# A change to a kernel

A Trainium2 kernel in raw Bass for eight cores. Each change is traced through the code before it is run; then its result is given, and at the end why.

## The inputs

From the reference program:

~~~python
D_MODEL = 1024
BATCH = 2
SEQ = 16384
DEPTH = 2
DEC_BATCH = 8
DEC_SEQ = 16
PAST_LEN = 1024
CHUNK = 64
WINDOW = 128
N_WIN_CHUNKS = WINDOW // CHUNK
HEAD_DIM = 64
N_Q_HEADS = 8
N_KV_HEADS = 2
GROUP = N_Q_HEADS // N_KV_HEADS
ATTN_WIDTH = N_Q_HEADS * HEAD_DIM
KV_WIDTH = N_KV_HEADS * HEAD_DIM
POOL_WINDOWS = (2, 4, 8, 16)
N_POOL_GROUPS = 4
POOL_WIDTH = 512
POOL_GROUP_DIM = POOL_WIDTH // N_POOL_GROUPS
POOL_MAXW = max(POOL_WINDOWS)
POOL_HIST = POOL_MAXW - 1
N_BRANCHES = 2
IN_WIDTH = ATTN_WIDTH + 2 * KV_WIDTH + POOL_WIDTH + N_BRANCHES * D_MODEL
D_FF = 2816
CONV_WIDTH = 3
CONV_HIST = CONV_WIDTH - 1
EPS = 1e-6
NEG_INF = -1e30
kernel_name = "hybrid_streaming_swa_pool_convffn_step"
def setup_inputs(seed: int = 0) -> dict:
    key = jax.random.key(seed)
    ks = jax.random.split(key, 24)
    def nrm(k, shape, scale):
        return jax.random.normal(k, shape, jnp.float32) * scale
    return {
        'x_prompt': nrm(ks[0], (BATCH, SEQ, D_MODEL), 1.0),
        'x_sample': nrm(ks[1], (DEC_BATCH, DEC_SEQ, D_MODEL), 1.0),
        'cache_k': nrm(ks[2], (DEPTH, DEC_BATCH, WINDOW, N_KV_HEADS, HEAD_DIM), 1.0),
        'cache_v': nrm(ks[3], (DEPTH, DEC_BATCH, WINDOW, N_KV_HEADS, HEAD_DIM), 1.0),
        'state_pool': nrm(ks[4], (DEPTH, DEC_BATCH, POOL_HIST, POOL_WIDTH), 1.0),
        'state_conv': nrm(ks[5], (DEPTH, DEC_BATCH, CONV_HIST, 2 * D_FF), 1.0),
        'norm_mix': 1.0 + nrm(ks[6], (DEPTH, D_MODEL), 0.05),
        'w_in': nrm(ks[7], (DEPTH, D_MODEL, IN_WIDTH), D_MODEL ** -0.5),
        'q_norm': 1.0 + nrm(ks[8], (DEPTH, HEAD_DIM), 0.05),
        'k_norm': 1.0 + nrm(ks[9], (DEPTH, HEAD_DIM), 0.05),
        'sinks': nrm(ks[10], (DEPTH, N_Q_HEADS), 1.0),
        'w_pool': nrm(ks[11], (DEPTH, N_POOL_GROUPS, POOL_GROUP_DIM, POOL_GROUP_DIM), POOL_GROUP_DIM ** -0.5),
        'pool_scale': 1.0 + nrm(ks[12], (DEPTH, POOL_WIDTH), 0.05),
        'w_br_attn': nrm(ks[13], (DEPTH, ATTN_WIDTH, D_MODEL), ATTN_WIDTH ** -0.5),
        'w_br_pool': nrm(ks[14], (DEPTH, POOL_WIDTH, D_MODEL), POOL_WIDTH ** -0.5),
        'gate_bias': nrm(ks[15], (DEPTH, N_BRANCHES, D_MODEL), 0.01),
        'w_out': nrm(ks[16], (DEPTH, D_MODEL, D_MODEL), D_MODEL ** -0.5),
        'norm_ffn': 1.0 + nrm(ks[17], (DEPTH, D_MODEL), 0.05),
        'w_up': nrm(ks[18], (DEPTH, D_MODEL, 2 * D_FF), D_MODEL ** -0.5),
        'conv_w': nrm(ks[19], (DEPTH, CONV_WIDTH, 2 * D_FF), CONV_WIDTH ** -0.5),
        'conv_b': nrm(ks[20], (DEPTH, 2 * D_FF), 0.01),
        'w_down': nrm(ks[21], (DEPTH, D_FF, D_MODEL), D_FF ** -0.5),
    }
~~~

## The kernel

This version passes the check below. Parts that the changes do not touch are left out, as marked.

~~~python
from contextlib import ExitStack
import numpy as np
import concourse.bass as bass
import concourse.mybir as mybir
from concourse.bass_utils import run_bass_kernel_spmd
F32 = mybir.dt.float32
BF16 = mybir.dt.bfloat16
ACTF = mybir.ActivationFunctionType
ALU = mybir.AluOpType
NCORES = 8
D = 1024
KT = 8
OWN = 4096
HALO = 384
TS = 16
TP = HALO + OWN
TT = TP + TS
EPS = 1e-6
DFF = 2816
NCH = 44
NJ = 22
PVL = 222
NXS = 4
NFG = 9
FW = 480
N0 = HALO + TS
NE = 194 + TS
MIX_UNITS = [("kv", 2048), ("q", 4096), ("pin", 4096), ("eg0", 4096), ("eg1", 4096), ("eg2", 4096), ("eg3", 4096),
             ("bra", 4096), ("brp", 4096), ("out0", 4096), ("out1", 4096)]
FFN_UNITS = [(f"up{f}", 4096) for f in range(11)] + [(f"dn{u}", 4096 if u < 5 else 2048) for u in range(6)]
UNITS = MIX_UNITS + FFN_UNITS
SIZE = dict(UNITS)
NU = len(UNITS)
UIDX = {n: i for i, (n, _) in enumerate(UNITS)}
OFF_G = [0, 8]
OFF_GB = 16
OFF_PS = 32
OFF_CW = [36, 80, 124]
OFF_CB = 168
OFF_GQ = 212
OFF_GK = 213
OFF_SK = 214
class Banks:
    def __init__(self, n=8):
        self.n = n
        self.clock = 0
        self.rel = {b: b - n for b in range(n)}
        self.busy = set()
        self.old = {}
    def get(self):
        b = min((b for b in range(self.n) if b not in self.busy), key=lambda x: self.rel[x])
        self.busy.add(b)
        return b
    def pair(self):
        c = [b for b in range(0, self.n, 2) if b not in self.busy and b + 1 not in self.busy]
        if not c:
            c = [b for b in range(self.n - 1) if b not in self.busy and b + 1 not in self.busy]
        b = min(c, key=lambda x: max(self.rel[x], self.rel[x + 1]))
        self.busy |= {b, b + 1}
        return b
    def put(self, *bs):
        for b in bs:
            self.clock += 1
            self.busy.discard(b)
            self.rel[b] = self.clock
# ... lines 66 to 76 left out
    g.N, g.PE, g.samp = N0, HALO, HALO
# ... lines 78 to 81 left out
    g.tiles = [0, 128, 256]
# ... lines 83 to 88 left out
        g.N = g.PE = 384 if l == 1 and i == 1 else 512
        g.C0, g.lead0, g.samp = 0, 0, None
        g.nsegs = g.rsegs = [(0, g.N, t)]
        g.tiles = list(range(0, g.N, 128))
# ... lines 93 to 107 left out
        g.samp = i == 0
# ... lines 109 to 123 left out
    def __init__(self):
        self.n = 0
        self.ends = {}
    def take(self, ended_by, slot=None):
        if slot is None:
            slot = self.n % NXS
            self.n += 1
        prev = self.ends.get(slot)
        self.ends[slot] = (f"xs{slot}", ended_by) if ended_by[0] == "st" else ("dve_xn", ended_by)
        return slot, prev
def order_of_work(mg, fg, nm):
    sl = Slots()
    out = []
    add = out.append
    ncast = [0]
    def cast():
        if ncast[0] < len(CASTS):
            add(("cast", ncast[0]))
            ncast[0] += 1
    def load(J, p, slot=None):
        J.slot[p], prev = sl.take((J.k, 2 * p + 1), slot)
        add(("load", J, p, prev))
    def rload(g, p, slot=None):
        g.slot[p], prev = sl.take(("st", g.k, p), slot)
        add(("rload", g, p, prev))
    def loads(J):
        for p in range(4):
            load(J, p)
    def scales(J):
        add(("root", J))
        for p in range(4):
            add(("scale", J, p))
    def projections(G, pooled=True):
        parts = [[("qk", G, "k"), ("sq", G, "k")]]
        for j in range(4):
            parts.append(([("pin", G, 3 - j), ("win", G, 3 - j)] if pooled else []) + [("qk", G, j), ("rms", G, "k" if j == 0 else j - 1), ("sq", G, j)]
                         + ([("dT", G, 4 - j)] if pooled and j else []))
        vs = list(range(len(G.tiles))) + (["s"] if G.samp else [])
        parts.append([("v", G, t) for t in vs[:2]])
        parts.append([("rms", G, 3)] + [("v", G, t) for t in vs[2:]] + ([("dT", G, 0)] if pooled else [])
                     + ([("pins", G)] if G.samp else []) + [("state", G)])
        return parts
    def att(G):
        n = len(G.att)
        steps = [[] for _ in range(2 * n + 1)]
        for a in range(n):
            steps[2 * a].append(("S", G, a))
            steps[2 * a + 1].append(("PV", G, a))
            steps[2 * a + 2].insert(0, ("T", G, a))
        return steps
    def att_close(*Gs):
        A = [(G, a) for G in Gs for a in range(len(G.att))]
        steps = []
        for i in range(len(A) + 2):
            steps.append(([("T",) + A[i - 2]] if 0 <= i - 2 < len(A) else []) + ([("PV",) + A[i - 1]] if 0 <= i - 1 < len(A) else [])
                         + ([("S",) + A[i]] if i < len(A) else []))
        return steps
    def mixer(l, i, steps):
        G, last = mg[l][i], i == 8
        job = nm[l, "f", 0] if last else nm[l, "m", i + 2] if 1 <= i <= 6 else None
        steps = list(steps)
        if last:
            for n in ("up0", "up1", "up2"):
                add(("wload", l, n))
        if job is not None:
            loads(job)
        for m in range(KT):
            add(("E", G, m))
            if steps:
                out.extend(steps.pop(0))
            if m in (1, 3, 5) and 1 <= i <= 7:
                cast()
            if job is not None:
                if 1 <= m <= 4:
                    add(("stat", job, m - 1))
                if m == 5:
                    add(("fold2", job))
                if m == 6:
                    add(("fold3", job))
            if last and m in (1, 3, 5):
                add(("wload", l, f"up{(m + 5) // 2}"))
                add(("wload", l, f"up{(m + 11) // 2}"))
        if last:
            add(("wload", l, "up9"))
            add(("wload", l, "up10"))
        if job is not None:
            scales(job)
        for p in range(4):
            rload(G, p)
        add(("F", G, 0, 0))
        while steps:
            out.extend(steps.pop(0))
        add(("F", G, 0, 1))
        for c in range(4):
            add(("Fx", G, c))
        add(("F", G, 1, 0))
        for c in range(4, 8):
            add(("Fx", G, c))
    def ffn_up(l, g, mid):
        for j in range(NJ):
            add(("up", g, j, 0))
            add(("up", g, j, 1))
            if j > 0:
                add(("gelu", g, j - 1))
            mid(j)
        add(("gelu", g, NJ - 1))
        if g.last or g.samp:
            add(("cstate", g))
# ... lines 232 to 247 left out
    def head():
        G0, G1, G2 = mg[0][0:3]
        n0, n1, n2 = (nm[0, "m", i] for i in range(3))
        for p in range(4):
            add(("x2k", n0, p))
        scales(n0)
        out.extend([("qk", G0, "k"), ("sq", G0, "k")])
        out.extend([("v", G0, t) for t in (0, 1, 2, "s")])
        add(("rms", G0, "k"))
        for p in range(4):
            add(("x2k", n1, p))
        scales(n1)
        add(("xe", G0))
        out.extend([("qk", G1, "k"), ("sq", G1, "k"), ("v", G1, 0), ("v", G1, 1), ("rms", G1, "k"), ("v", G1, 2), ("v", G1, 3)])
        for p in range(4):
            load(n2, p)
        for j in (3, 2, 1, 0):
            out.extend([("pin", G0, j), ("win", G0, j)])
        for j in (3, 2, 1):
            add(("pin", G1, j))
        for p in range(4):
            add(("stat", n2, p))
            add(("dT", G0, 3 - p))
        add(("pins", G0))
        add(("state", G0))
        for j in range(4):
            out.extend([("qk", G0, j), ("rms", G0, j - 1) if j else ("wpt", 0), ("sq", G0, j)])
        add(("rms", G0, 3))
        add(("fold2", n2))
        steps = att_close(G0)
        for j in range(4):
            out.extend([("qk", G1, j)] + ([("rms", G1, j - 1)] if j else []) + [("sq", G1, j)])
            if j == 0:
                add(("fold3", n2))
            if j in (1, 3):
                out.extend(steps.pop(0))
            add(("win", G1, 3 - j))
            add(("dT", G1, 3 - j))
            if j == 2:
                add(("pin", G1, 0))
                scales(n2)
        add(("rms", G1, 3))
        out.extend([("qk", G2, "k"), ("sq", G2, "k")])
        for j in range(4):
            out.extend([("pin", G2, 3 - j), ("win", G2, 3 - j), ("qk", G2, j), ("rms", G2, "k" if j == 0 else j - 1), ("sq", G2, j)])
            if j:
                add(("dT", G2, 4 - j))
            if steps:
                out.extend(steps.pop(0))
        out.extend([("v", G2, 0), ("v", G2, 1), ("rms", G2, 3), ("v", G2, 2), ("v", G2, 3), ("dT", G2, 0)])
        for g in range(4):
            add(("fold", 0, g))
    def change():
        g = fg[0][8]
        G0, G1, G2 = mg[1][0:3]
        n0, n1, n2 = (nm[1, "m", i] for i in range(3))
# ... lines 304 to 338 left out
        load(n2, 3, 3)
        for c in range(4):
            add(("dnx", g, c))
        for p in projections(G0):
            out.extend(p)
        add(("xe", G0))
        for p in range(4):
            if p < 3:
                add(("pin", G1, 3 - p))
            add(("stat", n2, p))
        add(("wpt", 1))
        steps = att_close(G0, G1)
# ... lines 351 to 373 left out
        for f in range(4):
            add(("fold", 1, f))
    for l in range(2):
        if l == 0:
            head()
        for i in range(9):
            steps = []
            if i < 8 and (i > 0 or l == 0):
                steps = att(mg[l][i + 1])
            mixer(l, i, steps)
            if 1 <= i <= 6:
                for p in projections(mg[l][i + 2]):
# ... lines 386 to 409 left out
CASTS = [(0, n) for n, _ in FFN_UNITS] + [(1, n) for n, _ in UNITS]
BASE = 16512
END = 229344
def build(marks, final):
    nc = bass.Bass("TRN2", target_bir_lowering=False)
    def din(name, shape, dt=F32):
        return nc.dram_tensor(name, list(shape), dt, kind="ExternalInput").ap()
    def dout(name, shape, dt=F32):
        return nc.dram_tensor(name, list(shape), dt, kind="ExternalOutput").ap()
# ... lines 419 to 443 left out
    xm = [nc.dram_tensor(f"xm{l}", [KT, 128, TT], F32, kind="Internal").ap() for l in range(2)]
    x1 = nc.dram_tensor("x1", [KT, 128, TT], F32, kind="Internal").ap()
    wb = nc.dram_tensor("wb", [2 * NU, 128, 4096], BF16, kind="Internal").ap()
    with ExitStack() as es:
        off = {}
        def tile(name, shape, dt, at_):
            n = (int(np.prod(shape[1:])) * (4 if dt == F32 else 2) + 31) // 32 * 32
            off[name] = (at_, at_ + n)
            assert at_ + n <= END, name
            return nc.alloc_sbuf_tensor_at(name, list(shape), dt, offset=at_)
        top = [BASE]
        def sb(name, shape, dt):
            t = tile(name, shape, dt, top[0])
            top[0] = off[name][1]
            return t
# ... lines 459 to 474 left out
        nhl = sb("nhl", [128, 2, 512], BF16)
        sqx = [sb(f"sqx{i}", [128, 512], F32) for i in range(3)]
# ... lines 477 to 479 left out
        def mixw(n):
            wt[n] = sb("w_" + n, [128, SIZE[n]], BF16)
# ... lines 482 to 488 left out
        PT = [sb(f"PT{i}", [128, 2, 1024], BF16) for i in range(2)]
        pinb = [sb(f"pinb{i}", [128, 528], F32) for i in range(3)]
        win = [sb(f"win{i}", [128, 528], F32) for i in range(2)]
# ... lines 492 to 494 left out
        wpt = sb("wpt_s", [128, 512], BF16)
# ... lines 496 to 526 left out
        M = off["mixT"][0]
        onesf = tile("onesf", [128, 128], F32, off["aT0"][0])
        srt = [tile(f"srt{i}", [128, 512], F32, off[f"tg0{i}"][0]) for i in range(2)]
        sq = [tile(f"sq{i}", [128, 512], BF16, off[f"tg1{i}"][0]) for i in range(2)]
# ... lines 531 to 546 left out
        psb = es.enter_context(nc.psum_tensor("psb", [128, 8, 512], F32))
        def pvc(l, o, n=1):
            return pv[:, l * PVL + o: l * PVL + o + n]
        def wv(n, k):
            return wt[n][:, 0:SIZE[n]].rearrange("p (k c) -> p k c", k=k)
        mg = [mixer_groups(l) for l in range(2)]
        fg = [ffn_groups(l) for l in range(2)]
        xn, aT, dT = [xn0, xn1], [aT0, aT1], [dT0, dT1]
# ... lines 555 to 586 left out
        for l in range(2):
            for g in mg[l]:
                J = nm[l, "m", g.i] = Norm()
# ... lines 590 to 592 left out
            for g in fg[l]:
                J = nm[l, "f", g.i] = Norm()
# ... lines 595 to 597 left out
        for (l, kind, i), J in nm.items():
            J.src = ("xT" if l == 0 else "x1") if kind == "m" else f"xm{l}"
            J.A, J.B = min(s[0] for s in J.segs), max(s[1] for s in J.segs)
            J.slot = {}
        AG = order_of_work(mg, fg, nm)
        dram = {"xT": xT, "x1": x1, "xm0": xm[0], "xm1": xm[1]}
        def stored_by(src, t, n):
            if src == "xT":
                return []
            gs, segs = (mg[int(src[2])], "rsegs") if src[1] == "m" else (fg[0], "osegs")
            return [g for g in gs for (a, b, u) in (g.rsegs if segs == "rsegs" else g.osegs) if u < t + n and t < u + b - a]
        def rows(x, p, t, n):
            return x[2 * p:2 * p + 2, :, t:t + n].rearrange("k p t -> p k t")
        sems, value, bank = {}, {}, {}
        def sem(name):
            if name not in sems:
                sems[name] = es.enter_context(nc.semaphore(name))
            return sems[name]
        def up(name, key, n=1):
            value[name] = value.get(name, 0) + n
            marks[name, key] = value[name]
            return sem(name), n
        def at(name, key):
            assert not final or (name, key) in marks, (name, key)
            return sem(name), marks.get((name, key), 0)
        sq_turn = {it[1:]: i for i, it in enumerate([it for it in AG if it[0] == "sq"])}
        sq_at = list(sq_turn)
# ... lines 625 to 630 left out
        def span_of(G, c):
            return 0 if c == "k" else G.C0
        def flat(G):
            return G.i < 3
        PB = Banks()
        def pe(e):
            def take(key, *ended):
                b = PB.get()
                bank[key] = b
                old = PB.old.get(b)
                PB.old[b] = ended
                return b, old
            e.wait_ge(*at("dve_const", 0))
            for it in AG:
                k, G = it[0], it[1]
                if k == "x2k":
# ... lines 647 to 652 left out
                    for h in range(2):
                        kk = 2 * p + h
                        e.wait_ge(*at("dve_x2" if h else "act_x2", (J.k, kk)))
                        e.matmul(out=psb[:, b, J.A:J.B], lhsT=onesf[:, :], rhs=sqx[kk % 3][:, J.A:J.B],
                                 start=kk == 0, stop=kk == 7).then_inc(*up("pe_x2", (J.k, kk)))
                elif k == "root" and G.keep is None:
# ... lines 659 to 662 left out
                    e.matmul(out=psb[:, b, G.A:G.B], lhsT=ones[:, :], rhs=nhl[:, 0, G.A:G.B],
                             start=True, stop=True).then_inc(*up("pe_norm", G.k))
                elif k == "scale" and it[2] == 3:
                    PB.put(bank["n", G.k])
                elif k == "qk":
# ... lines 668 to 672 left out
                        e.wait_ge(*at(*old))
                    if G.first and c in ("k", 0):
                        e.wait_ge(*at(f"w{G.l}_{n}", G.l))
                    for kk in range(KT):
                        if c == "k":
                            e.wait_ge(*at("dve_xn", (G.k, kk)))
                        ins = e.matmul(out=psb[:, b, a:G.N], lhsT=w[:, kk, col:col + 128], rhs=G.X[:, kk, a:G.N],
                                       start=kk == 0, stop=kk == KT - 1)
                    ins.then_inc(*up("pe_qk", (G.k, c)))
                elif k == "rms":
# ... lines 683 to 688 left out
                    e.matmul(out=psb[:, b, a:G.N], lhsT=bones[:, :], rhs=sq[s][:, a:G.N],
                             start=True, stop=True).then_inc(*up("pe_rms", (G.k, c)))
                    PB.put(b)
                    PB.put(bank["qk", G.k, c])
# ... lines 693 to 704 left out
                elif k == "pin":
# ... lines 706 to 714 left out
                    for kk in range(KT):
                        ins = e.matmul(out=psb[:, b, a:G.N], lhsT=w[:, kk, j * 128:(j + 1) * 128], rhs=G.X[:, kk, a:G.N],
                                       start=kk == 0, stop=kk == KT - 1)
                    ins.then_inc(*up("pe_pin", (G.k, j)))
                    if flat(G):
                        PB.put(b)
# ... lines 721 to 743 left out
                elif k == "PV":
# ... lines 745 to 753 left out
                    if a == 0:
                        e.wait_ge(*at("dve_v", (G.k, "s" if G.samp else len(G.tiles) - 1)))
                        if G.i < 2:
                            e.wait_ge(*at("pool_ones", G.l))
# ... lines 758 to 795 left out
                elif k == "E":
# ... lines 797 to 814 left out
                    for a in (1, 0):
# ... lines 816 to 826 left out
                        if m == 0 and a == 0:
                            e.wait_ge(*at("dve_aT", (G.k, len(G.att) - 1)))
                            if G.i == 0:
                                e.wait_ge(*at(f"w{G.l}_bra", G.l))
# ... lines 831 to 893 left out
        def act(e):
# ... lines 895 to 901 left out
            for it in AG:
                k, G = it[0], it[1]
                if k == "x2k":
# ... lines 905 to 911 left out
                    e.activation(out=sqx[kk % 3][:, J.A:J.B], in_=xst[J.keep][:, kk, J.A:J.B],
                                 func=ACTF.Square).then_inc(*up("act_x2", (J.k, kk)))
                    before = ("pe_x2", (J.k, 7))
                elif k == "stat":
                    J, p = it[1:]
                    s = J.slot[p]
                    if p == 0:
                        e.wait_ge(*at(*before))
                    before = ("pool_hl", (J.k, "sub"))
                    e.wait_ge(*at(f"xs{s}", ("ld", J.k, p)))
                    if J.zero is not None:
                        e.wait_ge(*at("pool_zero", (J.k, p)))
                    for h in range(2):
                        kk = 2 * p + h
                        if kk >= 3:
                            e.wait_ge(*at("pool_x2", (J.k, kk - 2)))
                        b = 0 if kk == 0 else 1 + kk % 2
                        e.activation(out=sqx[b][:, J.A:J.B], in_=xs[s][:, h, J.A:J.B],
                                     func=ACTF.Square).then_inc(*up("act_x2", (J.k, kk)))
                elif k == "fold2":
                    e.wait_ge(*at("pool_x2", (G.k, 7)))
                    for h in range(2):
                        e.activation(out=sqx[1][64 - h * 64:128 - h * 64, G.A:G.B], in_=sqx[0][h * 64:64 + h * 64, G.A:G.B],
                                     func=ACTF.Copy).then_inc(*up("act_fold", (G.k, h)))
                elif k == "fold3":
                    e.wait_ge(*at("pool_hl", (G.k, "sub")))
                    e.activation(out=nhl[0:64, 0, G.A:G.B], in_=nhl[0:64, 1, G.A:G.B],
                                 func=ACTF.Copy).then_inc(*up("act_hl", G.k))
                elif k == "root":
                    o = psb[:, bank["n", G.k], G.A:G.B]
                    if G.keep is None:
                        e.wait_ge(*at("pe_norm", G.k))
                    else:
                        e.wait_ge(*at("pe_x2", (G.k, 7)))
# ... lines 946 to 948 left out
                elif k == "sq":
                    c = it[2]
                    a, n = span_of(G, c), sq_turn[G, c]
                    if c == "k" and G.i >= 3:
                        e.wait_ge(*at("dve_mix", (mg[G.l][G.i - 2].k, 7)))
                    if G.l == 1 and G.first and c == "k":
                        e.wait_ge(*at("pool_mul", ("0f8", NJ - 3)))
                        e.wait_ge(*at("dve_mul", ("0f8", NJ - 1)))
                    e.wait_ge(*at("pe_qk", (G.k, c)))
                    e.activation(out=sq[n % 2][:, a:G.N], in_=psb[:, bank["qk", G.k, c], a:G.N],
                                 func=ACTF.Square).then_inc(*up("act_sq", (G.k, c)))
                elif k == "rms":
                    c = it[2]
                    a, n = span_of(G, c), sq_turn[G, c]
                    if n >= 2:
                        e.wait_ge(*at("dve_qk", (sq_at[n - 2][0].k, sq_at[n - 2][1])))
                    e.wait_ge(*at("pe_rms", (G.k, c)))
                    r = srt[n % 2][:, a:G.N]
                    e.activation(out=r, in_=psb[:, bank["rms", G.k, c], a:G.N], func=ACTF.Ln, bias=epst[:, 0:1],
# ... lines 968 to 970 left out
                elif k == "pin":
# ... lines 972 to 974 left out
                    if n >= 3:
                        P, pj = pin_at[n - 3]
                        e.wait_ge(*at("dve_dT", (P.k, pj)))
                        e.wait_ge(*at("pool_ph", (P.k, pj)))
                    e.wait_ge(*at("pe_pin", (G.k, j)))
                    if G.own:
                        e.activation(out=pb[:, 16:16 + G.N], in_=psb[:, b, 0:G.N], func=ACTF.Copy).then_inc(*up("act_pin", (G.k, j)))
# ... lines 982 to 1005 left out
                elif k == "E":
# ... lines 1007 to 1010 left out
                    if m == 0 and G.i + 1 < 9:
                        e.wait_ge(*at("dve_qk", (mg[G.l][max(2, G.i + 1)].k, 3)))
                    if n >= 2:
                        P, pm = mix_at[n - 2]
# ... lines 1015 to 1042 left out
                elif k == "wload":
                    l, n = it[1:]
                    i = l * NU + UIDX[n]
                    if n == "up0":
                        e.wait_ge(*at("pe_out", (mg[l][7].k, 7)))
                        e.wait_ge(*at("dve_res", (mg[l][7].k, 7)))
                        e.wait_ge(*at("pool_ph", (mg[l][8].k, 0)))
                        for st in ("st_kp", "st_ph", "st_kn", "st_pss"):
                            e.wait_ge(*at(st, l))
                        e.wait_ge(*at("st_o32", (mg[l][8].k, 3)))
                    elif n == "up9":
                        e.wait_ge(*at("dve_mix", (mg[l][8].k, 7)))
                    elif n == "dn0":
                        e.wait_ge(*at("pe_out", (mg[l][8].k, 7)))
                    elif n in ("kv", "q", "pin"):
                        e.wait_ge(*at("pe_up", ("0f8", {"kv": 1, "q": 3, "pin": 5}[n], 1)))
                    elif n == "eg0":
                        e.wait_ge(*at("dve_xn", (mg[1][2].k, 3)))
                    elif n == "brp":
                        e.wait_ge(*at("pe_dn", ("0f8", 7)))
# ... lines 1063 to 1067 left out
                    e.wait_ge(*at("dve_dn", (G.k, m)))
                    e.dma_start(out=yT_o[m, :, G.t0 - HALO:G.t0 - HALO + G.n], in_=xs[G.slot[p]][:, 1, 0:G.n]).then_inc(
                        *up("y_act", m, 16))
        def dve(e):
            e.memset(onesf[:], 1.0 / D)
            e.memset(epst[:], EPS)
            e.memset(ones[:], 1.0 / D)
# ... lines 1075 to 1079 left out
            for it in AG:
                k, G = it[0], it[1]
                if k == "x2k":
# ... lines 1083 to 1089 left out
                    x = xst[J.keep][:, kk, J.A:J.B]
                    e.tensor_tensor(out=sqx[kk % 3][:, J.A:J.B], in0=x, in1=x, op=ALU.mult).then_inc(*up("dve_x2", (J.k, kk)))
                elif k == "scale":
                    J, p = it[1:]
                    if p == 0:
                        if J.k == "1m1":
                            e.wait_ge(*at("pe_up", ("0f8", 7, 1)))
                        if J.lead0:
                            e.memset(J.dst[:, :, 0:J.lead0], 0.0)
                        e.wait_ge(*at("act_root", J.k))
                    X, o = (xs[J.slot[p]], 0) if J.keep is None else (xst[J.keep], 2 * p)
                    for h in range(2):
                        kk = 2 * p + h
                        e.scalar_tensor_tensor(out=J.dst[:, kk, J.A:J.B], in0=X[:, o + h, J.A:J.B], scalar=pvc(J.l, OFF_G[J.ni] + kk),
                                               in1=psb[:, bank["n", J.k], J.A:J.B], op0=ALU.mult, op1=ALU.mult).then_inc(
                            *up("dve_xn", (J.k, kk)))
                elif k == "xe":
                    e.wait_ge(*at("dve_xn", (G.k, 7)))
                    e.tensor_copy(out=xE[:, :, 0:G.N - G.C0], in_=G.X[:, :, G.C0:G.N]).then_inc(*up("dve_xe", G.k))
                elif k == "rms":
                    c = it[2]
                    r, b = srt[sq_turn[G, c] % 2], bank["qk", G.k, c]
                    if c == "k" and G.i >= 3:
                        P = mg[G.l][G.i - 1]
                        e.wait_ge(*at("pe_s", (P.k, len(P.att) - 1, 1)))
                    if c == "k" and G.l == 1 and (G.samp or G.last):
                        e.wait_ge(*at("st_kn" if G.samp else "st_kp", 0))
# ... lines 1117 to 1127 left out
                elif k == "v":
# ... lines 1129 to 1131 left out
                    if t == 0 and G.i >= 3:
                        P = mg[G.l][G.i - 1]
                        e.wait_ge(*at("pe_pv", (P.k, len(P.att) - 1)))
                    if t == "s" or (G.last and t == 3):
                        if (G.l, t) != (0, "s"):
                            e.wait_ge(*at("st_o32", (G0_.k, "s") if G.l == 0 else (GL.k, 3) if t == "s" else (mg[1][0].k, "s")))
                        e.wait_ge(*at("pe_v", (G.k, t)))
                        e.tensor_copy(out=o32[0:n, :], in_=src)
# ... lines 1140 to 1208 left out
                elif k == "PV":
                    a = it[2]
                    n, pi, b = G.att[a][1], att_turn[G, a] % 2, bank["pv", G.k, a]
                    O = psb[0:n, b:b + 2, 0:260].rearrange("p g (h e) -> p g h e", h=4)
# ... lines 1213 to 1224 left out
                elif k == "T":
# ... lines 1226 to 1228 left out
                    e.wait_ge(*at("pe_t", (G.k, a)))
                    e.tensor_copy(out=G.eA[:, :, col - G.off:col - G.off + n], in_=o[:, 0:4, 0:n]).then_inc(*up("dve_aT", (G.k, a)))
                elif k == "fold":
                    l, f = it[1:]
# ... lines 1233 to 1257 left out
                elif k == "up":
# ... lines 1259 to 1261 left out
                    b = bank["up", G.k, j, h]
                    e.wait_ge(*at("act_st" if G.last or G.samp else "act_ev", (G.k, j, h)))
                    e.scalar_tensor_tensor(out=u, in0=psb[:, b, 1:1 + G.NN], scalar=pvc(G.l, OFF_CW[1] + c), in1=u,
                                           op0=ALU.mult, op1=ALU.add).then_inc(*up("dve_tap1", (G.k, j, h)))
# ... lines 1266 to 1299 left out
        for (G, j) in pin_at:
            win_first[G, j] = 1 - z
            z = win_last[G, j] = (1 - z + j) % 2
        def first_load(e, n, parts=1):
            h = SIZE[n] // parts
            for i in range(parts):
                e.dma_start(out=wt[n][:, i * h:(i + 1) * h], in_=wun[UIDX[n], :, i * h:(i + 1) * h]).then_inc(*up("w0_" + n, 0, 16))
        def pool(e):
# ... lines 1308 to 1316 left out
            first_load(e, "pin", 2)
            e.wait_ge(*at("xs1", ("ld", mg[0][2].k, 1)))
            first_load(e, "q", 2)
            e.dma_start(out=ident[:], in_=ident_d).then_inc(*up("c_ident", 0, 16))
            e.dma_start(out=kcache[:], in_=ckT_d[0]).then_inc(*up("kcache", 0, 16))
            e.dma_start(out=Vcache[:, :, 0:64], in_=cv_d[0]).then_inc(*up("Vcache", 0, 16))
            for n in ("brp", "eg0", "bra", "eg1", "eg2", "eg3"):
                first_load(e, n)
            e.wait_ge(*at("dve_xn", (mg[0][1].k, 7)))
            first_load(e, "out0")
            for it in AG:
# ... lines 1328 to 1330 left out
                    if prev:
                        e.wait_ge(*at(*prev))
                    e.memset(xs[J.slot[p]][:, :, J.zero[0]:J.zero[1]], 0.0).then_inc(*up("pool_zero", (J.k, p)))
                elif k == "stat":
                    J, p = it[1:]
                    for h in range(2):
                        kk = 2 * p + h
                        if kk == 0:
                            continue
                        e.wait_ge(*at("act_x2", (J.k, kk)))
                        if kk > 1:
                            e.wait_ge(*at("pool_x2", (J.k, kk - 1)))
                        e.tensor_tensor(out=sqx[0][:, J.A:J.B], in0=sqx[0][:, J.A:J.B], in1=sqx[1 + kk % 2][:, J.A:J.B],
                                        op=ALU.add).then_inc(*up("pool_x2", (J.k, kk)))
                elif k == "fold2":
                    A, B = G.A, G.B
                    e.wait_ge(*at("act_fold", (G.k, 1)))
                    e.tensor_tensor(out=sqx[0][:, A:B], in0=sqx[0][:, A:B], in1=sqx[1][:, A:B], op=ALU.add).then_inc(*up("pool_hl", (G.k, "sum")))
                    if G in norm_before:
                        e.wait_ge(*at("pe_norm", norm_before[G].k))
                    e.wait_ge(*at("pool_hl", (G.k, "sum")))
                    e.tensor_copy(out=nhl[:, 1, A:B], in_=sqx[0][:, A:B]).then_inc(*up("pool_hl", (G.k, "high")))
                    e.wait_ge(*at("pool_hl", (G.k, "high")))
                    e.tensor_tensor(out=nhl[:, 0, A:B], in0=sqx[0][:, A:B], in1=nhl[:, 1, A:B],
                                    op=ALU.subtract).then_inc(*up("pool_hl", (G.k, "sub")))
                elif k == "win":
                    j = it[2]
                    i = pin_turn[G, j]
                    pb, n = pinb[i % 3], G.N if G.own else G.PE - G.C0
                    if G.own:
                        P = mg[G.l][G.i - 1]
# ... lines 1362 to 1388 left out
                elif k == "E" and G.l == 0 and G.i == 0 and it[2] == 0:
                    e.wait_ge(*at("pe_s", (mg[0][1].k, len(mg[0][1].att) - 1, 1)))
                    first_load(e, "out1")
                elif k == "cast":
# ... lines 1393 to 1432 left out
                    e.memset(Vg0[:, 2, :, 64:66], 1.0)
                    e.tensor_copy(out=Vg0[:, 0:2, :, 64:66].rearrange("p t g e -> p (t g) e"),
                                  in_=hvt[:, 0:1].unsqueeze(1).to_broadcast([128, 4, 2])).then_inc(*up("pool_ones", 1))
        norm_before = {}
        js = [it[1] for it in AG if it[0] == "fold2"]
        for a, b in zip(js, js[1:]):
            norm_before[b] = a
        def sp(e):
            e.dma_start(out=pv[:, 0:PVL], in_=pvec[:, 0:PVL]).then_inc(*up("c_pv", 0, 16))
            e.dma_start(out=xst[0][:, 0:2, :], in_=x0p[0]).then_inc(*up("xst0_0", 0, 16))
# ... lines 1443 to 1550 left out
def build_nc():
    marks = {}
    build(marks, False)
    return build(marks, True)
def _fm(a, k):
    C = a.shape[1]
    return np.ascontiguousarray(a.reshape(k, 128, C).transpose(1, 0, 2)).reshape(128, k * C)
def _pack_units(w_in, w_br_attn, w_br_pool, w_out, w_up, w_down):
    out = np.zeros((2 * NU, 128, 4096), np.float32)
    def put(l, n, a):
        out[l * NU + UIDX[n], :, 0:a.shape[1]] = a
# ... lines 1562 to 1616 left out
_NC_CACHE = {}
def kernel(x_prompt, x_sample, cache_k, cache_v, state_pool, state_conv,
# ... lines 1619 to 1623 left out
    wpt = np.ascontiguousarray(f(w_pool).transpose(0, 3, 1, 2)).reshape(2, 128, 512)
    pvt = _pack_vec(f(norm_mix), f(norm_ffn), f(gate_bias), f(pool_scale), f(conv_w), f(conv_b), f(q_norm), f(k_norm), f(sinks))
    expA, expB, ident, inv_any, inv_first = _const_tables()
    B = x_prompt.shape[0]
# ... lines 1628 to 1652 left out
    R = res.results
# ... lines 1654 to 1661 left out
    def kfix(a):
        return np.ascontiguousarray(a.transpose(0, 2, 1)).reshape(2, a.shape[2], 2, 64)
    def pfix(a):
        return np.ascontiguousarray(a[:, :, :, 1:16].transpose(0, 3, 2, 1)).reshape(2, 15, 512)
    def cfix(a):
        return np.ascontiguousarray(a.transpose(0, 3, 2, 1)).reshape(2, 2, NCH * 128)
# ... lines 1668 to 1680 left out
~~~

## The check

Each version is built for the chip and then run in the instruction-level simulator with its race detector on. The run must end, and the outputs must be finite and agree with the reference within bounds. A version can fail by a data race, a semaphore race, a deadlock, NaN or inf, wrong values, a read of memory that it has not written, or a refusal by the build. The simulator fills memory that was never written with NaN and refuses most reads of bytes that still belong to an earlier tile.

## Change 1, to the kernel above

~~~diff
--- before.py
+++ after.py
@@ -154,15 +154,16 @@
         for p in range(4):
             add(("scale", J, p))
     def projections(G, pooled=True):
-        parts = [[("qk", G, "k"), ("sq", G, "k")]]
-        for j in range(4):
-            parts.append(([("pin", G, 3 - j), ("win", G, 3 - j)] if pooled else []) + [("qk", G, j), ("rms", G, "k" if j == 0 else j - 1), ("sq", G, j)]
-                         + ([("dT", G, 4 - j)] if pooled and j else []))
-        vs = list(range(len(G.tiles))) + (["s"] if G.samp else [])
-        parts.append([("v", G, t) for t in vs[:2]])
-        parts.append([("rms", G, 3)] + [("v", G, t) for t in vs[2:]] + ([("dT", G, 0)] if pooled else [])
-                     + ([("pins", G)] if G.samp else []) + [("state", G)])
-        return parts
+        vs = [("v", G, t) for t in list(range(len(G.tiles))) + (["s"] if G.samp else [])]
+        def p(j):
+            return [("pin", G, j), ("win", G, j)] if pooled else []
+        def d(j):
+            return [("dT", G, j)] if pooled else []
+        def q(c):
+            return [("qk", G, c), ("sq", G, c)]
+        return [q("k"), p(3) + q(0) + [("rms", G, "k")], p(2) + q(1) + [("rms", G, 0)], p(1) + q(2) + d(3) + [("rms", G, 1)],
+                q(3) + p(0) + d(2) + ([] if pooled else vs[:2]) + [("rms", G, 2)], (vs[:2] if pooled else []) + [("rms", G, 3)] + d(1) + vs[2:] + d(0)
+                + ([("pins", G)] if G.samp else []) + [("state", G)]]
     def att(G):
         n = len(G.att)
         steps = [[] for _ in range(2 * n + 1)]
@@ -263,38 +264,32 @@
             load(n2, p)
         for j in (3, 2, 1, 0):
             out.extend([("pin", G0, j), ("win", G0, j)])
-        for j in (3, 2, 1):
-            add(("pin", G1, j))
-        for p in range(4):
-            add(("stat", n2, p))
-            add(("dT", G0, 3 - p))
-        add(("pins", G0))
-        add(("state", G0))
-        for j in range(4):
-            out.extend([("qk", G0, j), ("rms", G0, j - 1) if j else ("wpt", 0), ("sq", G0, j)])
-        add(("rms", G0, 3))
-        add(("fold2", n2))
+        add(("dT", G0, 3))
+        for j in (3, 2, 1, 0):
+            if j:
+                add(("dT", G0, j - 1))
+                out.extend([("pin", G1, j), ("win", G1, j)])
+            add(("stat", n2, 3 - j))
+        out.extend([("pins", G0), ("state", G0), ("fold2", n2), ("wpt", 0)])
+        Q = [(G, c) for c in range(4) for G in (G0, G1)]
+        for n in range(10):
+            if n < 8:
+                out.extend([("qk",) + Q[n], ("sq",) + Q[n]])
+            if n >= 2:
+                add(("rms",) + Q[n - 2])
+            if n == 0:
+                add(("fold3", n2))
+            if n == 2:
+                scales(n2)
+            if n % 2 and n < 8:
+                add(("dT", G1, 3 - n // 2))
+            if n == 1:
+                out.extend([("pin", G1, 0), ("win", G1, 0)])
         steps = att_close(G0)
-        for j in range(4):
-            out.extend([("qk", G1, j)] + ([("rms", G1, j - 1)] if j else []) + [("sq", G1, j)])
-            if j == 0:
-                add(("fold3", n2))
-            if j in (1, 3):
-                out.extend(steps.pop(0))
-            add(("win", G1, 3 - j))
-            add(("dT", G1, 3 - j))
-            if j == 2:
-                add(("pin", G1, 0))
-                scales(n2)
-        add(("rms", G1, 3))
-        out.extend([("qk", G2, "k"), ("sq", G2, "k")])
-        for j in range(4):
-            out.extend([("pin", G2, 3 - j), ("win", G2, 3 - j), ("qk", G2, j), ("rms", G2, "k" if j == 0 else j - 1), ("sq", G2, j)])
-            if j:
-                add(("dT", G2, 4 - j))
+        for part in projections(G2):
+            out.extend(part)
             if steps:
                 out.extend(steps.pop(0))
-        out.extend([("v", G2, 0), ("v", G2, 1), ("rms", G2, 3), ("v", G2, 2), ("v", G2, 3), ("dT", G2, 0)])
         for g in range(4):
             add(("fold", 0, g))
     def change():
@@ -599,6 +594,7 @@
             J.src = ("xT" if l == 0 else "x1") if kind == "m" else f"xm{l}"
             J.A, J.B = min(s[0] for s in J.segs), max(s[1] for s in J.segs)
             J.slot = {}
+            J.adds = "dve" if J.k == "0m2" else "pool"
         AG = order_of_work(mg, fg, nm)
         dram = {"xT": xT, "x1": x1, "xm0": xm[0], "xm1": xm[1]}
         def stored_by(src, t, n):
@@ -917,24 +913,24 @@
                     s = J.slot[p]
                     if p == 0:
                         e.wait_ge(*at(*before))
-                    before = ("pool_hl", (J.k, "sub"))
+                    before = (f"{J.adds}_hl", (J.k, "sub"))
                     e.wait_ge(*at(f"xs{s}", ("ld", J.k, p)))
                     if J.zero is not None:
                         e.wait_ge(*at("pool_zero", (J.k, p)))
                     for h in range(2):
                         kk = 2 * p + h
                         if kk >= 3:
-                            e.wait_ge(*at("pool_x2", (J.k, kk - 2)))
+                            e.wait_ge(*at(f"{J.adds}_x2s", (J.k, kk - 2)))
                         b = 0 if kk == 0 else 1 + kk % 2
                         e.activation(out=sqx[b][:, J.A:J.B], in_=xs[s][:, h, J.A:J.B],
                                      func=ACTF.Square).then_inc(*up("act_x2", (J.k, kk)))
                 elif k == "fold2":
-                    e.wait_ge(*at("pool_x2", (G.k, 7)))
+                    e.wait_ge(*at(f"{G.adds}_x2s", (G.k, 7)))
                     for h in range(2):
                         e.activation(out=sqx[1][64 - h * 64:128 - h * 64, G.A:G.B], in_=sqx[0][h * 64:64 + h * 64, G.A:G.B],
                                      func=ACTF.Copy).then_inc(*up("act_fold", (G.k, h)))
                 elif k == "fold3":
-                    e.wait_ge(*at("pool_hl", (G.k, "sub")))
+                    e.wait_ge(*at(f"{G.adds}_hl", (G.k, "sub")))
                     e.activation(out=nhl[0:64, 0, G.A:G.B], in_=nhl[0:64, 1, G.A:G.B],
                                  func=ACTF.Copy).then_inc(*up("act_hl", G.k))
                 elif k == "root":
@@ -1068,6 +1064,32 @@
                     e.wait_ge(*at("dve_dn", (G.k, m)))
                     e.dma_start(out=yT_o[m, :, G.t0 - HALO:G.t0 - HALO + G.n], in_=xs[G.slot[p]][:, 1, 0:G.n]).then_inc(
                         *up("y_act", m, 16))
+        norm_before = {}
+        js = [it[1] for it in AG if it[0] == "fold2"]
+        for a, b in zip(js, js[1:]):
+            norm_before[b] = a
+        def add_squares(e, J, p):
+            for h in range(2):
+                kk = 2 * p + h
+                if kk == 0:
+                    continue
+                e.wait_ge(*at("act_x2", (J.k, kk)))
+                if kk > 1:
+                    e.wait_ge(*at(f"{J.adds}_x2s", (J.k, kk - 1)))
+                e.tensor_tensor(out=sqx[0][:, J.A:J.B], in0=sqx[0][:, J.A:J.B], in1=sqx[1 + kk % 2][:, J.A:J.B],
+                                op=ALU.add).then_inc(*up(f"{J.adds}_x2s", (J.k, kk)))
+        def halves_of_sum(e, J):
+            A, B = J.A, J.B
+            e.wait_ge(*at("act_fold", (J.k, 1)))
+            e.tensor_tensor(out=sqx[0][:, A:B], in0=sqx[0][:, A:B], in1=sqx[1][:, A:B],
+                            op=ALU.add).then_inc(*up(f"{J.adds}_hl", (J.k, "sum")))
+            if J in norm_before:
+                e.wait_ge(*at("pe_norm", norm_before[J].k))
+            e.wait_ge(*at(f"{J.adds}_hl", (J.k, "sum")))
+            e.tensor_copy(out=nhl[:, 1, A:B], in_=sqx[0][:, A:B]).then_inc(*up(f"{J.adds}_hl", (J.k, "high")))
+            e.wait_ge(*at(f"{J.adds}_hl", (J.k, "high")))
+            e.tensor_tensor(out=nhl[:, 0, A:B], in0=sqx[0][:, A:B], in1=nhl[:, 1, A:B],
+                            op=ALU.subtract).then_inc(*up(f"{J.adds}_hl", (J.k, "sub")))
         def dve(e):
             e.memset(onesf[:], 1.0 / D)
             e.memset(epst[:], EPS)
@@ -1103,6 +1125,10 @@
                         e.scalar_tensor_tensor(out=J.dst[:, kk, J.A:J.B], in0=X[:, o + h, J.A:J.B], scalar=pvc(J.l, OFF_G[J.ni] + kk),
                                                in1=psb[:, bank["n", J.k], J.A:J.B], op0=ALU.mult, op1=ALU.mult).then_inc(
                             *up("dve_xn", (J.k, kk)))
+                elif k == "stat" and G.adds == "dve":
+                    add_squares(e, G, it[2])
+                elif k == "fold2" and G.adds == "dve":
+                    halves_of_sum(e, G)
                 elif k == "xe":
                     e.wait_ge(*at("dve_xn", (G.k, 7)))
                     e.tensor_copy(out=xE[:, :, 0:G.N - G.C0], in_=G.X[:, :, G.C0:G.N]).then_inc(*up("dve_xe", G.k))
@@ -1331,28 +1357,10 @@
                     if prev:
                         e.wait_ge(*at(*prev))
                     e.memset(xs[J.slot[p]][:, :, J.zero[0]:J.zero[1]], 0.0).then_inc(*up("pool_zero", (J.k, p)))
-                elif k == "stat":
-                    J, p = it[1:]
-                    for h in range(2):
-                        kk = 2 * p + h
-                        if kk == 0:
-                            continue
-                        e.wait_ge(*at("act_x2", (J.k, kk)))
-                        if kk > 1:
-                            e.wait_ge(*at("pool_x2", (J.k, kk - 1)))
-                        e.tensor_tensor(out=sqx[0][:, J.A:J.B], in0=sqx[0][:, J.A:J.B], in1=sqx[1 + kk % 2][:, J.A:J.B],
-                                        op=ALU.add).then_inc(*up("pool_x2", (J.k, kk)))
-                elif k == "fold2":
-                    A, B = G.A, G.B
-                    e.wait_ge(*at("act_fold", (G.k, 1)))
-                    e.tensor_tensor(out=sqx[0][:, A:B], in0=sqx[0][:, A:B], in1=sqx[1][:, A:B], op=ALU.add).then_inc(*up("pool_hl", (G.k, "sum")))
-                    if G in norm_before:
-                        e.wait_ge(*at("pe_norm", norm_before[G].k))
-                    e.wait_ge(*at("pool_hl", (G.k, "sum")))
-                    e.tensor_copy(out=nhl[:, 1, A:B], in_=sqx[0][:, A:B]).then_inc(*up("pool_hl", (G.k, "high")))
-                    e.wait_ge(*at("pool_hl", (G.k, "high")))
-                    e.tensor_tensor(out=nhl[:, 0, A:B], in0=sqx[0][:, A:B], in1=nhl[:, 1, A:B],
-                                    op=ALU.subtract).then_inc(*up("pool_hl", (G.k, "sub")))
+                elif k == "stat" and G.adds == "pool":
+                    add_squares(e, G, it[2])
+                elif k == "fold2" and G.adds == "pool":
+                    halves_of_sum(e, G)
                 elif k == "win":
                     j = it[2]
                     i = pin_turn[G, j]
@@ -1433,10 +1441,6 @@
                     e.memset(Vg0[:, 2, :, 64:66], 1.0)
                     e.tensor_copy(out=Vg0[:, 0:2, :, 64:66].rearrange("p t g e -> p (t g) e"),
                                   in_=hvt[:, 0:1].unsqueeze(1).to_broadcast([128, 4, 2])).then_inc(*up("pool_ones", 1))
-        norm_before = {}
-        js = [it[1] for it in AG if it[0] == "fold2"]
-        for a, b in zip(js, js[1:]):
-            norm_before[b] = a
         def sp(e):
             e.dma_start(out=pv[:, 0:PVL], in_=pvec[:, 0:PVL]).then_inc(*up("c_pv", 0, 16))
             e.dma_start(out=xst[0][:, 0:2, :], in_=x0p[0]).then_inc(*up("xst0_0", 0, 16))
~~~

### Trace

1. The hunks, in diff order.
   - `projections`: reorders the items; `qk` and `sq` of a column now stand together, with the `rms` of the previous column after them. Touches the PSUM banks of `qk`/`rms`, `sq[2]`, `srt[2]`, `pinb`, `win`.
   - `head`: interleaves the four q columns of G0 and G1 in `Q`, with `rms` two places behind; moves `stat`, `fold2`, `fold3` and `scales(n2)`; G2 goes through `projections`.
   - `J.adds`: "dve" for job 0m2, "pool" for the others.
   - ACT `stat`, `fold2`, `fold3`: wait on `{adds}_x2s` and `{adds}_hl`.
   - New helpers `add_squares` and `halves_of_sum`; `norm_before` moves up.
   - DVE gets `stat` and `fold2` branches; Pool keeps its own for the other jobs.

2. Names first. `add_squares` increments `f"{J.adds}_x2s"`. DVE already increments `dve_x2` in the `x2k` branch, so the added `s` keeps the two counters apart. The printed ACT readers use the same f-strings. For job 0m2 the marks are `dve_x2s` and `dve_hl`; for others `pool_x2s` and `pool_hl`. `norm_before` is filled before the engine functions are called, as both helpers read it from the enclosing scope. Readers in left-out lines cannot be checked.

3. Is the DVE adder ordered with itself? The Trainium skill says on its Vector engine page that the pipeline drain does not make a same-engine read-after-write safe. `add_squares` waits on `(J.k, kk - 1)` before each sum for kk > 1; `halves_of_sum` waits on "sum" and then "high". For kk = 1 it waits on `act_x2` of kk = 1, which follows kk = 0 in the ACT count, so `sqx[0]` is written. The step from kk = 7 to "sum" goes through ACT: `fold2` waits on `dve_x2s` of 7, and DVE waits on `act_fold`. Each link is present.

4. Buffer reuse in `stat`: ACT at kk = 3 writes `sqx[2]`, last read by the sum of kk = 1, and waits on `x2s` of kk - 2 = 1. At kk = 7 it waits on 5. The next job waits through `before` on `dve_hl` "sub" of 0m2. Job 0m2 is the first in `js`, so it has no `norm_before` entry; the following job on Pool waits on `pe_norm` of 0m2. Operands are SBUF tiles with equal start partitions, which DVE accepts.

5. Order of 0m2's tail: `fold2` comes before `Q`, `fold3` at n = 0, `scales(n2)` at n = 2. ACT `fold3` waits on `dve_hl` "sub", which DVE reaches in list order behind `dT`, `pins` and `state`. No printed wait in that chain points to a later item.

6. Banks: at n = 2 the columns Q0, Q1 and Q2 are held when `rms` takes a fourth; it then frees its own bank and that of Q0. With the bank of the norm job this stays under eight in the printed lines. `PB.get` finds a free bank.

7. Now `sq` in `projections`. The buffer is `sq[n % 2]` with n from `sq_turn`, and there are two: `sq = [tile(f"sq{i}", ...) for i in range(2)]`. What keeps ACT from overwriting a square that PE still has to read? The whole ACT branch is printed; for a non-k column it waits only on `pe_qk` of the column. Protection can therefore come from that wait, where PE's `rms` matmul stands ahead of the awaited `qk`, or from an earlier ACT item, such as ACT's `rms`, which waits on `pe_rms`. In `projections` the turns, counted from the group's first, are k = 0, column 0 = 1, column 1 = 2, column 2 = 3, column 3 = 4. Column 1 is squared after `("rms", G, "k")`, column 2 after `rms` 0, column 3 after `rms` 1. So turn n always follows `rms` of turn n - 2, and this hunk holds.

8. The same question for `head`. Earlier `sq` items are G0 k (turn 0) and G1 k (turn 1), both with their `rms` already done. The columns Q0 to Q7 get turns 2 to 9. The loop emits for n: `qk`, `sq` of Q[n], then `rms` of Q[n-2].
   - n = 0: `qk`, `sq` of (G0, 0), turn 2, into `sq[0]`.
   - n = 1: `qk`, `sq` of (G1, 0), turn 3, into `sq[1]`.
   - n = 2: `qk`, `sq` of (G0, 1), turn 4, into `sq[0]` again, and only then `rms` of (G0, 0), turn 2, which reads `sq[0]`.

9. PE at n = 2 runs the eight matmuls of `qk` (G0, 1), increments `pe_qk`, and goes on to the `rms` matmul with `rhs=sq[s][:, a:G.N]`. ACT at n = 2 waits on that same `pe_qk` and then writes `sq[0]`. ACT's own `rms` of (G0, 0), whose wait on `pe_rms` would order the write, is the next item after it. The last earlier `pe_rms` that ACT waited for is that of G1 k.

10. Can another line close it? The `sq` branch of ACT has no further condition that applies: `c == "k"` is false and `G.l` is 0. The other waits at n = 0 and 1, such as `dve_hl` in `fold3` and the `pin` waits, stand before PE's `qk` (G0, 1) completes and cannot cover a PE instruction issued after it. Lines 683 to 688, the start of PE's `rms`, are left out, but any wait there on PE holds the reader back further; it cannot make ACT's write come after the read. A wait for the later square would order the pair but then feed the wrong column.

11. The replaced order, `("qk", G1, j)`, `rms` j-1, `sq` j, had put ACT's wait for the previous `pe_rms` before each new square. The new distance of two needs three buffers, or a wait, and neither is in the diff. The same collision recurs at n = 3 on `sq[1]`, and on to n = 7: turn 9 against turn 7.

12. `srt[n % 2]` beside it: ACT's `rms` waits on `dve_qk` of turn n - 2, so that buffer is guarded. `pin` keeps its `n >= 3` waits on `dve_dT` and `pool_ph`. The `win` waits are partly left out.

13. Weighing: ACT's write of turn 4 to `sq[0]` and PE's read of turn 2 from it start from the same `pe_qk` increment, with nothing between them, on every schedule. Wrong q norms would follow from the overwritten squares, but the unordered pair is met first. No printed wait forms a cycle before it. The forecast is a data race on `sq[0]` in the head of layer 0.

Verdict before the run: it fails with a data race (chance of passing: 3 in 100).

### Result

The version failed with a data race.

~~~text
RaceCondition: Single-core race (core 0)
WRITE(sq0_128) without proper synchronization with prior op READ(sq0_128) which is PE instruction #187, but this WRITE is only synchronized with PE instructions through #186.
Prior Instruction I-409 :  PE Matmult out=[dt.float32@psb_set+1726:[[4096, 128], [1, 210]]] in=[dt.bfloat16@sq0_128_set+190:[[512, 128], [1, 210]], dt.bfloat16@bones_s_49_set:[[128, 128], [1, 128]]] start_tensor_calc=True stop_tensor_calc=True tile_size=(128, 128) tile_position=(0, 0)  update:S[pe_rms]++1
Current Instruction I-21735 : ACT Activation out=[dt.bfloat16@sq0_128_set+190:[[512, 128], [1, 210]]] in=[dt.float32@psb_set+1214:[[4096, 128], [1, 210]], 0, 1, 0] func=ActivationFunctionType.Square  update:S[act_sq]++1
~~~

## Trying a fix

Steps 8 and 9 found this fault. PE #187 is the bank-sum matmul I-409 for (G0, 0), reading `sq0_128`; I-21735 squares (G0, 1) into it, ordered only through #186. Each `rms` must precede the `sq` two turns later; reordering does that without a third buffer.

~~~diff
--- before.py
+++ after.py
@@ -275,7 +275,9 @@
         for n in range(10):
             if n < 8:
-                out.extend([("qk",) + Q[n], ("sq",) + Q[n]])
+                add(("qk",) + Q[n])
             if n >= 2:
                 add(("rms",) + Q[n - 2])
+            if n < 8:
+                add(("sq",) + Q[n])
             if n == 0:
                 add(("fold3", n2))
~~~

ACT now passes its `pe_rms` wait for turn n - 2 before squaring turn n, for all eight columns. PE skips `sq` items, so its order and the bank choices stay the same, and the turn numbers do not move. The awaited matmul needs an earlier square, not the one moved behind it, so no cycle appears. `projections` already keeps this distance. The remaining risk is a second fault in the moved `dT`, `win` or `stat` items, whose waits are partly left out. Chance of passing: 82 in 100.

The patched version failed with a data race.

~~~text
RaceCondition: Single-core race (core 0)
WRITE(xn0_68) without proper synchronization with prior op READ(xn0_68) which is PE instruction #198, but this WRITE is only synchronized with PE instructions through #188.
Prior Instruction I-426 :  PE Matmult out=[dt.float32@psb_set+3774:[[4096, 128], [1, 210]]] in=[dt.bfloat16@xn0_68_set+190:[[4096, 128], [1, 210]], dt.bfloat16@w_q_70_set+256:[[4096, 128], [1, 128]]] start_tensor_calc=True stop_tensor_calc=False tile_size=(128, 128) tile_position=(0, 0) 
[cut]
~~~

### A second try, on top of the first

The first fault is gone: PE #187 is no longer reported, and a second fault it hid now shows. PE #198, I-426, reads `xn0_68` from column 190 with `w_q` at 256, so it is the first matmul of `qk` (G0, 2), at n = 4. The line naming the writer is cut; the likely writer is DVE's `scale` of n2, into the buffer G0 shares with G2. The change put `scales(n2)` at n = 2. Its only order with PE is `act_root`, reached through `pe_norm`. From #187, the `rms` of (G0, 0), the norm matmul is #188, `qk` (G1, 1) is #189 to #196, its following `rms` #197, then #198. The norm matmul must follow G0's last read, `qk` (G0, 3) at n = 6. Moving `scales(n2)` there covers columns 1 to 3 through the same semaphore, without a new wait.

~~~diff
--- before.py
+++ after.py
@@ -282,5 +282,5 @@
             if n == 0:
                 add(("fold3", n2))
-            if n == 2:
+            if n == 6:
                 scales(n2)
             if n % 2 and n < 8:
~~~

At n = 6 the norm matmul comes after all four q columns of G0, and its `pe_norm` count covers them before ACT's root and DVE's scale. G0's `pin`, `pins` and `v` items stand earlier, and G2's first `qk` still comes later and waits on `dve_xn`. The norm bank is taken at another place, which shifts later bank choices; few banks are held there. A third fault in the reordered G2 or layer 1 items remains possible. Chance of passing: 77 in 100.

The patched version passed the check.

The pass bears out the move of `scales(n2)`: the norm matmul now follows `qk` (G0, 3), so both faults are cured in the simulator; the patched version was not run on a chip. That G0 and G2 share `xn0` rests on the left-out lines that set `J.dst`. The message's line for the writer is cut, so DVE's `scale` of n2 is inferred; the #188 bound and the pass after moving only `scales(n2)` support it. Given up are each `sq` ahead of the earlier `rms`, and the normalisation of G2 at n = 2. The interleaving and the DVE adder stay. The printed lines show no further place to mend.

## Why change 1 failed

Two rewrites had lost their order.

For `sq[n % 2]`, a square may be written only after PE's `rms` matmul of turn n - 2. Before the change ACT's `rms` of the preceding column, with its wait on `pe_rms`, stood in front of each such square.

For `xn0`, the norm matmul orders DVE's rewrite only behind PE work issued before it. So here, where G0's `qk` read `xn0` and DVE has no other wait for them, `scales(n2)` must follow G0's last `qk`. Before the change it stood in the G1 loop, after all four q columns of G0.

The rule comes from the messages and the Trainium skill's architecture overview: engines run in parallel, and unsynchronised access to one memory is a real hazard. On a chip, q projections or q norms could come out wrong; that was not run.

The trace in hindsight. The forecast was right; steps 8 and 9 decided it. The trace missed the second fault: step 5 follows the moved `scales(n2)` for deadlock but does not ask who still reads the buffer it rewrites.

Step 2 says of `norm_before` that "both helpers read it"; only `halves_of_sum` does. The later collisions of step 11, n = 3 to 7, were not reported by any run; placing `rms` before `sq` covers them as well. The patched version passed with the trace's closed points on names and `sqx` unchanged.

To carry over. When a reordering lets a producer run further ahead of its consumer, compare the new distance with the number of buffers, and look before each rewrite for a wait, the item's own or that of an earlier item on the same engine, that covers the consumer's last read. Do this for every buffer that a moved item writes: a wait on another engine's count covers only the work issued before that count.
